# A change to a kernel

A Trainium2 kernel in raw Bass. Each change is traced through the code before it is run; then its result is given, and at the end why.

## The inputs

From the reference program:

~~~python
D_MODEL = 1024
BATCH = 1
SEQ = 512
DEPTH = 1
DEC_BATCH = 8
DEC_SEQ = 4
PAST_LEN = 1024
PAGE_SIZE = 128
D_CONV = D_MODEL // 2
CONV_W = 31
N_HEADS = 16
HEAD_DIM = D_MODEL // N_HEADS
N_KV_HEADS = 4
KV_GROUP = N_HEADS // N_KV_HEADS
IDX_HEADS = 8
IDX_DIM = 64
TOPK_MAX = 256
Q_BLOCK = 128
ROPE_THETA = 500000.0
ROPE_FRAC = 4
PEER_HEADS = 8
PEER_NKEYS = 128
PEER_N_EXPERTS = PEER_NKEYS * PEER_NKEYS
PEER_DQ = 128
PEER_TOPK = 16
PEER_BLOCK = 128
ALPHA = (2.0 * DEPTH) ** 0.25
BETA = (8.0 * DEPTH) ** -0.25
LN_EPS = 1e-5
kernel_name = 'gated_conformer_dsa_peer_decoder_step'
_gather_rows = jax.vmap(lambda a, i: jnp.take(a, i, axis=0))
_drawn_inputs = setup_inputs
def setup_inputs(seed: int = 0) -> dict:
    key = jax.random.key(seed)
    ks = jax.random.split(key, 24)
    n_pages = PAST_LEN // PAGE_SIZE
    n_used = DEC_BATCH * n_pages
    n_pool = n_used + max(1, n_used // 4)
    nrm = lambda k, shape: jax.random.normal(k, shape, dtype=jnp.float32)
    sizes, _ = _proj_layout()
    col_scale = jnp.concatenate([jnp.full((s,), sc, dtype=jnp.float32) for s, sc in
                                 zip(sizes, (1.0, 1.0, 1.0, BETA, 1.0, 1.0, 1.0, 1.0, 1.0))])
    page_table = jax.random.permutation(ks[0], n_pool)[:n_used].reshape(DEC_BATCH, n_pages).astype(jnp.int32)
    return {
        'x_prompt': nrm(ks[1], (BATCH, SEQ, D_MODEL)),
        'x_sample': nrm(ks[2], (DEC_BATCH, DEC_SEQ, D_MODEL)),
        'cache_k': nrm(ks[3], (n_pool, PAGE_SIZE, N_KV_HEADS, HEAD_DIM)),
        'cache_v': nrm(ks[4], (n_pool, PAGE_SIZE, N_KV_HEADS, HEAD_DIM)) * BETA,
        'cache_kidx': nrm(ks[5], (n_pool, PAGE_SIZE, IDX_DIM)),
        'state_conv': nrm(ks[6], (DEC_BATCH, CONV_W - 1, D_CONV)) * 0.5,
        'page_table': page_table,
        'w_in': nrm(ks[7], (D_MODEL, sum(sizes))) * D_MODEL ** -0.5 * col_scale,
        'conv_w': nrm(ks[8], (CONV_W, D_CONV)) * CONV_W ** -0.5,
        'conv_b': nrm(ks[9], (D_CONV,)) * 0.01,
        'conv_ln_g': 1.0 + 0.05 * nrm(ks[10], (D_CONV,)),
        'conv_ln_b': 0.01 * nrm(ks[11], (D_CONV,)),
        'w_conv_out': nrm(ks[12], (D_CONV, D_MODEL)) * D_CONV ** -0.5 * BETA,
        'w_out': nrm(ks[13], (D_MODEL, D_MODEL)) * D_MODEL ** -0.5 * BETA,
        'ln1_g': 1.0 + 0.05 * nrm(ks[14], (D_MODEL,)),
        'ln1_b': 0.01 * nrm(ks[15], (D_MODEL,)),
        'peer_w_query': nrm(ks[16], (D_MODEL, PEER_HEADS, PEER_DQ)) * D_MODEL ** -0.5,
        'peer_keys1': nrm(ks[17], (PEER_HEADS, PEER_NKEYS, PEER_DQ // 2)) * (PEER_DQ // 2) ** -0.5,
        'peer_keys2': nrm(ks[18], (PEER_HEADS, PEER_NKEYS, PEER_DQ // 2)) * (PEER_DQ // 2) ** -0.5,
        'peer_u': nrm(ks[19], (PEER_N_EXPERTS, D_MODEL)) * D_MODEL ** -0.5,
        'peer_v': nrm(ks[20], (PEER_N_EXPERTS, D_MODEL)) * BETA,
        'ln2_g': 1.0 + 0.05 * nrm(ks[21], (D_MODEL,)),
        'ln2_b': 0.01 * nrm(ks[22], (D_MODEL,)),
    }
def setup_inputs(seed=0):
    import zlib
    import numpy as np
    out = dict(_drawn_inputs(seed))
    spreads = {}
    factors = {'conv_b': 4.539, 'conv_ln_b': 6.29, 'ln2_b': 5.67}
    for name, (base, spread) in spreads.items():
        noise = np.random.default_rng([zlib.crc32(name.encode()), seed]).standard_normal(out[name].shape)
        drawn = base * np.exp(spread * noise) if base else spread * noise
        out[name] = __import__('jax').numpy.asarray(drawn.astype(out[name].dtype))
    for name, factor in factors.items():
        out[name] = (out[name] * factor).astype(out[name].dtype)
    return out
~~~

## The kernel

This version passes the check below. Parts that the changes do not touch are left out, as marked.

~~~python
from contextlib import ExitStack
import itertools
import numpy as np
import concourse.bass as bass
from concourse import mybir
F32 = mybir.dt.float32
U32 = mybir.dt.uint32
I32 = mybir.dt.int32
ALU = mybir.AluOpType
ACT = mybir.ActivationFunctionType
AX = mybir.AxisListType
P = 128
D_MODEL = 1024
SEQ = 512
N_TILES = SEQ // P
DEC_BATCH, DEC_SEQ = 8, 4
N_SAMPLE = DEC_BATCH * DEC_SEQ
N_TOKENS = SEQ + N_SAMPLE
PAST_LEN, PAGE = 1024, 128
N_PAGES = PAST_LEN // PAGE
N_POOL = 80
D_CONV, CONV_W = 512, 31
N_HEADS, HEAD_DIM, N_KV = 16, 64, 4
KV_GROUP = N_HEADS // N_KV
D_KV = N_KV * HEAD_DIM
IDX_HEADS, IDX_DIM = 8, 64
# ... lines 27 to 30 left out
PEER_HEADS, PEER_NKEYS, PEER_DQ, PEER_TOPK = 8, 128, 128, 16
SLOTS = PEER_HEADS * PEER_TOPK
# ... lines 33 to 35 left out
IDX_SCALE = (IDX_HEADS * IDX_DIM) ** -0.5
KC = D_MODEL // P
CC = D_CONV // P
# ... lines 39 to 41 left out
Z_A, Z_B = 0, D_CONV
Z_Q = Z_B + D_CONV
Z_K = Z_Q + N_HEADS * HEAD_DIM
Z_QI = Z_K + D_KV
Z_KI = Z_QI + IDX_HEADS * IDX_DIM
Z_V = Z_KI + IDX_DIM
Z_WI = Z_V + D_KV
Z_GC = Z_WI + IDX_HEADS
Z_GA = Z_GC + D_MODEL
Z_COLS = Z_GA + D_MODEL
N_ROT = (Z_V - Z_Q) // HEAD_DIM
HEAD_AT = [(2 * (i // 8) + i % 2) * KV_GROUP + i // 2 % KV_GROUP for i in range(N_HEADS)]
BLK = 512
N_BLK = Z_COLS // BLK
BLK_REST = Z_COLS - N_BLK * BLK
PLACES, W_PLACES, END_PLACES = 11, 6, 8
QUAD, N_QUADS, LONE = 32, 4, 2
CONV_PARAMS = CONV_W + 3
QB = 2 * DEC_SEQ
HALF = P // 2
DEC_PAIRS = DEC_BATCH // 2
S_HEADS = PEER_HEADS // 4
# ... lines 64 to 66 left out
def _build(nc, io, ctx):
# ... lines 68 to 70 left out
        def mark(self, ins):
            ins.then_inc(self.sem, 1)
            self.n += 1
            return self.n
        def until(self, n):
            self.eng.wait_ge(self.sem, n)
        def link(self, ins):
            self.until(self.mark(ins))
    def sb(name, cols, parts=P, dt=F32):
        return ctx.enter_context(nc.sbuf_tensor(name, [parts, cols], dt))
    w_conv_out = sb("w_conv_out_s", CC * D_MODEL)
    w_out = sb("w_out_s", KC * D_MODEL)
    w_query = sb("w_query_s", KC * D_MODEL)
    peer_keys = sb("peer_keys_s", PEER_HEADS * PEER_NKEYS)
    ident = sb("ident_s", P)
    conv_p = sb("conv_p", CC * CONV_PARAMS)
    rope = sb("rope_s", 2 * ROPE_DIM)
    zt = sb("zt", Z_COLS)
    small = sb("small", 944)
    z_stages = sb("z_stages", 2 * BLK)
    z_stage_b = z_stages[:, 0:BLK]
    N_PAIRS, IDX_PAIRS, KV_PAIRS = N_HEADS // 2, IDX_HEADS // 2, N_KV // 2
    keep = sb("keep", KV_PAIRS * SEQ + SEQ + N_TILES * D_KV)
    kT = keep[:, 0:1024]
    kiT = keep[:, 1024:1536]
# ... lines 96 to 99 left out
    soft_score = sb("soft_score", 6 * SEQ)
# ... lines 101 to 104 left out
    conv_acc = sb("conv_acc", D_CONV)
    causal = conv_acc
    U_COLS = CC * (P + CONV_W - 1)
    uah = sb("uah", U_COLS + 2 * D_MODEL)
    uT = uah[:, 0:U_COLS]
    actT = uah[:, U_COLS:U_COLS + D_MODEL]
    late = sb("late", D_MODEL + 4 * SLOTS + 8 * SLOTS)
# ... lines 112 to 121 left out
    bank = [ctx.enter_context(nc.psum_tensor(f"bank{i}", [P, BLK], F32)) for i in range(4)]
    acc = ctx.enter_context(nc.psum_tensor("acc", [P, D_MODEL], F32))
    wide = ctx.enter_context(nc.psum_tensor("wide", [P, D_MODEL], F32))
    s_bank = bank[0:2]
    t_bank = bank[2:4]
    zs = nc.dram_tensor("z_rows", (N_TILES + 1, P, Z_COLS), F32, kind="Internal").ap()
    att_s = nc.dram_tensor("att_sample", (DEC_BATCH, HALF, HEAD_DIM), F32, kind="Internal").ap()
# ... lines 129 to 143 left out
    wou = w_out[:, :].rearrange("p (c n) -> p c n", c=KC)
    wqu = w_query[:, :].rearrange("p (c n) -> p c n", c=KC)
    pk = peer_keys[:, :].rearrange("p (h n) -> p h n", h=PEER_HEADS)
    cp = conv_p[:, :].rearrange("p (c n) -> p c n", c=CC)
# ... lines 148 to 182 left out
    zero = small[:, 816:944]
# ... lines 184 to 199 left out
    def sem(name):
        return ctx.enter_context(nc.semaphore(name))
# ... lines 202 to 213 left out
    z_loaded = sem("z_loaded")
# ... lines 215 to 232 left out
    conv_done = sem("conv_done")
# ... lines 234 to 239 left out
    conv_mm = sem("conv_mm")
# ... lines 241 to 287 left out
    page_in = sem("page_in")
    kidx_in = [sem("kidx_in0"), sem("kidx_in1")]
    v_pages_in = [sem("v_pages_in0"), sem("v_pages_in1")]
    vnew_in = sem("vnew_in")
    w_query_back = sem("w_query_back")
    k_in = [sem("k_in0"), sem("k_in1")]
    s_idx_mm = sem("s_idx_mm")
    s_idx_relu = sem("s_idx_relu")
    s_idx_sum = sem("s_idx_sum")
    s_wsel = sem("s_wsel")
# ... lines 298 to 301 left out
    s_qk = sem("s_qk")
    s_max = sem("s_max")
    s_exp = sem("s_exp")
    s_pt = sem("s_pt")
    s_ptc = sem("s_ptc")
# ... lines 307 to 327 stand in the diff
        j_apart = soft_score[rows, at:at + 2 * 96].rearrange("p (j n) -> p j n", j=2)
# ... lines 329 to 344 stand in the diff
    page_s = small[0:1, 192:192 + DEC_BATCH * N_PAGES].bitcast(I32)
    S_T = N_TILES
    block = ctx.enter_context(nc.Block())
    GROUPS = 6
# ... lines 349 to 390 left out
               (0.497, 485.0), (0.51, 488.0), (0.537, 500.0), (0.541, 501.0), (0.549, 504.0), (0.558, 507.0),
               (0.56, 508.0), (0.618, 532.0), (0.63, 537.0), (0.638, 540.0), (0.648, 543.0), (0.65, 544.0),
               (0.69, 561.0), (0.70, 565.0), (0.71, 568.0), (0.982, 665.0), (1.0, 669.0))
    CLOCK_T = ((0.0, 0.0), (0.012, 10.0), (0.02, 12.0), (0.05, 22.0), (0.09, 36.0), (0.2, 75.0), (0.48, 160.0),
# ... lines 395 to 401 stand in the diff
        start = step_at(t - 1) + FRONT_LAG if t >= 2 else 0.0
        for x in pieces:
            yield start + float(np.interp(x, *zip(*clock)))
# ... lines 405 to 427 left out
    def idx_before(t):
        return sum(IDX_HEADS // heads_per_group(k, IDX_HEADS) for k in range(1, t))
# ... lines 430 to 434 left out
    def loads_of(t):
        return 48 * t + 32
    def rows_stored(t):
# ... lines 438 to 444 stand in the diff
    def dots_before(t):
        return t * SLOTS
    def sums_before(v):
# ... lines 448 to 450 left out
    def homes():
        last, landed, age, order = [None] * PLACES, [0] * PLACES, [0] * PLACES, None
        n_free, n_end = 3 * P // 4, [f for _, f in FETCHES].index(("v", LAST, 0))
        for n, (_, f) in enumerate(FETCHES):
# ... lines 455 to 464 left out
    HOMES = dict(homes())
# ... lines 466 to 485 left out
        while any(x.at is not None for x in strands):
# ... lines 487 to 490 left out
        for _ in merge(*pieces):
            pass
    @block.sync
    def _(sp):
# ... lines 495 to 499 left out
        def weight_half(slot, k, lo, hi):
            i, rows = block_of(k)[0], chunk_rows(k)
            src = io["w_in"][i][:, rows, lo:hi] if i < N_BLK else io["w_in_rest"]
# ... lines 503 to 537 left out
        def front(t):
# ... lines 539 to 547 left out
            if t == LAST:
                sp.wait_ge(u_ready, t + 1)
                sp.dma_start(io["conv_prompt"], zt[P - (CONV_W - 1):P, Z_A:Z_A + D_CONV]).then_inc(rows_out, 16)
# ... lines 551 to 554 left out
            sp.dma_start(io["k_prompt"][t], zt[:, Z_K:Z_K + D_KV]).then_inc(rows_out, 16)
            sp.dma_start(io["v_prompt"][t], zt[:, Z_V:Z_V + D_KV]).then_inc(rows_out, 16)
            sp.dma_start(io["kidx_prompt"][t], zt[:, Z_KI:Z_KI + IDX_DIM]).then_inc(rows_out, 16)
            if t == 1:
                yield 0.25
                sp.wait_ge(z_stored_b[0], blocks_stored(N_BLK + 1, 0) - 16)
                sp.dma_start(zt[:, Z_EARLY:], zs[1, :, Z_EARLY:]).then_inc(z_rest_in, 16)
# ... lines 562 to 564 left out
        def finish(t, params, y):
# ... lines 566 to 579 left out
            else:
                for j in range(N_QUADS):
                    rows, m = slice(QUAD * j, QUAD * j + N_SAMPLE // N_QUADS), N_SAMPLE // N_QUADS
                    sp.dma_start(io["y_sample"][m * j:m * (j + 1), :], y[rows, :]).then_inc(y_stored, 16)
# ... lines 584 to 596 stand in the diff
            tile_loads(S_T, n)
# ... lines 598 to 613 stand in the diff
                         io["state_conv"][:, DEC_SEQ:, :]).then_inc(rows_out, 16)
            sp.wait_ge(roped, S_T + 1)
# ... lines 616 to 628 stand in the diff
                for r in range(2):
                    for g in range(N_KV):
                        rows = slice(N_HEADS * g, N_HEADS * (g + 1))
# ... lines 632 to 660 stand in the diff
            for b in range(DEC_BATCH):
                rows = att_s[b].rearrange("(h q) d -> q h d", q=DEC_SEQ)
                dst = zt[b * DEC_SEQ:(b + 1) * DEC_SEQ, Z_Q:Z_Q + D_MODEL].rearrange("q (h d) -> q h d", h=N_HEADS)
                sp.dma_start(dst, rows).then_inc(scratch_in, 16)
            norm_loads(S_T, n, io["x_rows"][S_T, 0:n, :])
        run(first_pass(), second_pass(), *(timed(front(t), t) for t in range(N_TILES)), timed(front_sample(), S_T),
            *(finish(t, ln2_soft, soft[:, 0:D_MODEL]) for t in range(LAST - 1)), finish(LAST - 1, ln2_ring, y_ring))
        n = N_SAMPLE
# ... lines 669 to 684 left out
    def _(pool):
        for dst in (uT, kT, kiT, vrows):
            nc.gpsimd.memset(dst, 0.0).then_inc(s_zero, 1)
        nc.gpsimd.memset(zero, 0.0).then_inc(s_zero, 1)
        for dst, src in ((ident, "ident"), (conv_p, "conv_params")):
            pool.dma_start(dst[:, :], io[src]).then_inc(consts_in, 16)
# ... lines 691 to 693 left out
        def fetch(f, table, numbers):
            place, _, previous = HOMES[f]
# ... lines 696 to 713 left out
        for ready, dst, src in ((6, w_conv_out, "w_conv_out"), (12, w_out, "w_out"), (18, peer_keys, "peer_keys"),
                                (18, w_query, "w_query")):
            pool.wait_ge(w_used, ready)
            pool.dma_start(dst[:, :], io[src]).then_inc(weights_in[src], 16)
        for _, (table, tile, number) in FETCHES:
# ... lines 719 to 731 left out
    def _(act):
        chain = Chain(act, act_chain)
# ... lines 734 to 754 left out
        def store_blocks():
            for g in range(N_TARGETS * (N_BLK + 1)):
                i, j = g // N_TARGETS, g % N_TARGETS
                sample = j == N_TARGETS - 1
                width = width_of(i)
# ... lines 760 to 783 left out
        def copy_group(g, dst, src):
            act.wait_ge(transposed, g + 1)
            nc.scalar.copy(dst, src).then_inc(t_copied, 1)
# ... lines 787 to 849 left out
        def attention(t, lo, hi):
# ... lines 851 to 853 left out
            def exp(g):
                act.wait_ge(maxed, before + g + 1)
                for k in range(per):
                    at, cols = g * per + k, slice(k * seen, (k + 1) * seen)
# ... lines 858 to 910 left out
        def rectified(t):
            seen, per = (t + 1) * P, heads_per_group(t, IDX_HEADS)
            for g in range(IDX_HEADS // per):
                yield AT_IDX + 0.005 * per * g + 0.001
                act.wait_ge(idx_mm, idx_before(t) + g + 1)
                if g >= 2:
                    act.wait_ge(idx_used, (t - 1) * IDX_HEADS + per * (g - 1))
                nc.scalar.activation(sc2[:, g % 2, 0:per * seen], s_bank[g % 2][:, 0:per * seen],
                                     ACT.Relu).then_inc(idx_relu, 1)
        def front_sample():
# ... lines 921 to 934 stand in the diff
            act.wait_ge(transposed, base + 5)
            for c in range(CC):
                last = nc.scalar.copy(smp_uT[:, c, :, CONV_W - 1:],
# ... lines 938 to 961 stand in the diff
                    act.wait_ge(s_qk, p)
                for r in range(2):
                    new = slice((2 * p + r) * DEC_SEQ, (2 * p + r + 1) * DEC_SEQ)
                    for half in range(2):
                        rows = slice(HEAD_DIM * half, HEAD_DIM * (half + 1))
                        last = nc.scalar.copy(query_block(rows, r, half), smp_qall[rows, :, :, new])
                last.then_inc(s_qbd, 1)
            yield AT_S_ATT - 0.02
            queries_of(0)
            for p in range(DEC_PAIRS):
# ... lines 972 to 981 left out
                for j, (src, lo, hi) in enumerate(((t_bank[1], 0, 4), (wide[:, 0:BLK], 4, 8))):
                    yield at + (0.42 + 0.05 * j) * S_ATT_STEP
                    act.wait_ge(s_pt, p * 3 + j + 1)
                    if j == 0 and p:
                        act.wait_ge(s_pv, p)
                    nc.scalar.copy(smp_pt[:, lo:hi, :], src[:, :].rearrange("p (t n) -> p t n", t=4)).then_inc(s_ptc, 1)
                act.wait_ge(s_pt, p * 3 + 3)
# ... lines 989 to 997 stand in the diff
            act.wait_ge(dotted, dots_before(v) + n)
            nc.scalar.activation(gelu_a[:, 0:n], dots[:, 0:n], ACT.Gelu).then_inc(gelued, 1)
        def weights(v):
# ... lines 1001 to 1003 left out
            acc_v = wide if v == S_T else acc
            nc.scalar.copy(wT[:, 0:tokens(v)], acc_v[:, 0:tokens(v)]).then_inc(wT_ready, 1)
# ... lines 1006 to 1039 left out
    def _(pe):
        def first_pass():
            pe.wait_ge(xT_in, 16)
            for h in range(N_HALVES):
                i, half = block_of(h)
                lo, hi = needed(i)
                width, chunks = hi - lo, KC // 2 if h < 2 * N_BLK else KC
# ... lines 1047 to 1058 left out
        def second_pass():
            x = (xT_1, xT_2, xT_3, xT_s)
            for k in range(N_HALVES):
                i, half = block_of(k)
                width, chunks = width_of(i), KC // 2 if k < 2 * N_BLK else KC
# ... lines 1064 to 1088 left out
        def indices_T(u, n):
            pe.wait_ge(routed, heads_routed(u))
            if u == S_T:
                for k in range(N_QUADS):
                    rows = slice(QUAD * k, QUAD * (k + 1))
# ... lines 1094 to 1098 left out
        def transpose_group(dst, parts, n, width):
            for i, part in enumerate(parts):
                last = nc.tensor.transpose(dst[0:width, i * n:(i + 1) * n], part, ident[0:n, 0:n])
            last.then_inc(transposed, 1)
# ... lines 1103 to 1116 left out
        def conv(t, n):
# ... lines 1118 to 1136 left out
            if t == 0:
                pe.wait_ge(weights_in["w_conv_out"], 16)
            yield from product(wide, n, cy3, wco, CC, conv_mm, conv_at(0.51, n), conv_at(0.537, n))
        def tail(t, n):
# ... lines 1141 to 1147 left out
            yield from product(wide, n, aT3, wou, KC, out_mm, tail_at(0.56, n), tail_at(0.618, n))
            yield tail_at(0.638, n)
            pe.wait_ge(h_ready, t + 1)
            halves(h_of[t % 2], n, h_trans)
            yield tail_at(0.648, n)
            pe.wait_ge(h_copied, 2 * t + 2)
            if t == 0:
# ... lines 1155 to 1161 stand in the diff
                        yield tail_at(0.65 + 0.02 * r + 0.0025 * c, n)
                    last = nc.tensor.matmul(s_bank[r][0:n, :], aT3[:, c, 0:n], wqu[:, c, r * BLK:(r + 1) * BLK],
                                            start=(c == 0), stop=(c == KC - 1))
                last.then_inc(pq_mm, 1)
# ... lines 1166 to 1170 left out
            for j in range(2 if t == S_T else 0):
                rows = slice(64 * j, 64 * j + 64)
# ... lines 1173 to 1179 left out
            for j in range(0 if t == S_T else 4):
                rows = slice(64 * (j % 2), 64 * (j % 2) + 64)
# ... lines 1182 to 1210 left out
        def front(t):
            first = groups_before(t)
            pairs = lambda col, k: [zt[:, col + P * i:col + P * (i + 1)] for i in range(k)]
            def index_keys():
                ki = zt[:, Z_KI:Z_KI + IDX_DIM]
# ... lines 1216 to 1252 left out
        def attention(t, at, lo, hi):
# ... lines 1254 to 1279 left out
            for g in range(n_groups):
# ... lines 1281 to 1292 left out
                if t and g == n_groups // 2:
                    pe.wait_ge(conv_done, t + 1)
# ... lines 1295 to 1303 left out
        def front_sample():
            n = N_SAMPLE
            base = groups_before(N_TILES)
            yield 0.02
            indices_T(LAST, P)
# ... lines 1309 to 1319 stand in the diff
            pe.wait_ge(t_copied, base + 3)
            transpose_group(t_bank[0], [zt[0:n, Z_A + P * c:Z_A + P * (c + 1)] for c in range(CC)], n, P)
            yield 0.04
# ... lines 1323 to 1353 stand in the diff
                        yield at + step * i
                    if i == 2 and p:
                        pe.wait_ge(s_ptc, 3 * p)
                    for j in range(3):
                        for r in range(2):
                            b, rows = 2 * p + r, slice(HALF * r, HALF * (r + 1))
# ... lines 1360 to 1366 stand in the diff
                                                    skip_group_check=True)
                last.then_inc(s_qk, 1)
            yield AT_S_ATT - 0.02
            pe.wait_ge(s_bias, 1)
            yield from scores(0, AT_S_ATT - 0.02, 0.005)
            for p in range(DEC_PAIRS):
                at = AT_S_ATT + p * S_ATT_STEP
                yield at + 0.4 * S_ATT_STEP
                pe.wait_ge(s_exp, p + 1)
                for dst, lo in ((t_bank[1], 0), (wide, 4)):
                    for j in range(4):
                        last = nc.tensor.transpose(dst[:, j * P:(j + 1) * P], smp_p[:, (lo + j) * P:(lo + j + 1) * P],
                                                   ident[:, :])
                    last.then_inc(s_pt, 1)
                nc.tensor.transpose(t_bank[0][0:DEC_SEQ, P:2 * P], smp_p[:, PAST_LEN:], ident[:, :]).then_inc(s_pt, 1)
                if p + 1 < DEC_PAIRS:
                    yield at + 0.5 * S_ATT_STEP
# ... lines 1384 to 1391 stand in the diff
                for j in range(N_PAGES + 1):
                    for r in range(2):
                        rows, values = (P, smp_v[r][:, j, :]) if j < N_PAGES else (DEC_SEQ, smp_vnew[:, 2 * p + r, :])
                        last = nc.tensor.matmul(wide[HALF * r:HALF * (r + 1), BLK:BLK + D_KV],
                                                smp_pt[0:rows, j, HALF * r:HALF * (r + 1)], values, start=(j == 0),
                                                stop=(j == N_PAGES), skip_group_check=True)
                last.then_inc(s_pv, 1)
            yield from tail(S_T, n)
        def weights_T(v):
# ... lines 1401 to 1406 left out
            if v == S_T:
                pe.wait_ge(h_rows_in, 16 * N_QUADS)
                for k in range(N_QUADS):
                    rows = slice(QUAD * k, QUAD * (k + 1))
# ... lines 1411 to 1413 left out
            else:
                nc.tensor.transpose(acc_v[:, 0:P], w_v, ident[:, :]).then_inc(w_trans, 1)
            pe.wait_ge(alpha_ready, 1)
            pe.wait_ge(wT_ready, v + 1)
            for half in range(2):
                last = nc.tensor.matmul(acc_v[:, half * BLK:(half + 1) * BLK], alpha_id,
                                        h_of[v % 2][:, half * BLK:(half + 1) * BLK], start=True, stop=False,
                                        skip_group_check=True)
            last.then_inc(h_added, 1)
        def expert_pair(v, i):
# ... lines 1424 to 1426 left out
            for k in (i, i + 1):
                place, landed, _ = HOMES["v", v, k]
# ... lines 1429 to 1455 left out
    def _(dve):
        chains = [Chain(dve, x) for x in dve_chain]
        ln2 = Chain(dve, ln2_chain)
        V = nc.vector
# ... lines 1460 to 1489 left out
        def norm(chain, dst, src, n, width, number, second=False):
# ... lines 1491 to 1591 left out
        def taps(t, lo, hi):
            chain, last = chains[t], [0] * CC
            for k in range(CONV_W):
# ... lines 1595 to 1597 left out
                for c in range(CC):
                    src = uT3[:, c, k:k + P]
                    if k == 0:
                        ins = V.tensor_scalar(ca3[:, c, :], src, cp[:, c, 0:1], cp[:, c, CONV_W:CONV_W + 1], ALU.mult,
                                              ALU.add)
                    else:
                        chain.until(last[c])
                        ins = V.scalar_tensor_tensor(ca3[:, c, :], src, cp[:, c, k:k + 1], ca3[:, c, :], ALU.mult,
# ... lines 1606 to 1619 left out
        def attention(t, lo, hi):
# ... lines 1621 to 1623 left out
            for g in range(n_groups):
# ... lines 1625 to 1628 left out
                for k in range(per):
                    h, cols = g * per + k, slice(k * seen, (k + 1) * seen)
# ... lines 1631 to 1634 left out
                heads = slice(g * per, (g + 1) * per)
# ... lines 1636 to 1642 left out
        def front(t):
# ... lines 1644 to 1646 left out
            if t == 0:
# ... lines 1648 to 1653 left out
                V.nop().then_inc(conv_done, 1)
            else:
# ... lines 1656 to 1660 left out
                for x in range(IDX_HEADS):
# ... lines 1662 to 1665 left out
                    V.scalar_tensor_tensor(score[:, 0:seen], sc2[:, g % 2, k * seen:(k + 1) * seen], wi_s[:, h:h + 1],
                                           causal[:, 0:seen] if x == 0 else score[:, 0:seen], ALU.mult,
                                           ALU.add).then_inc(idx_used, 1)
                    dve.wait_ge(idx_used, (t - 1) * IDX_HEADS + x + 1)
# ... lines 1670 to 1676 left out
            V.tensor_tensor(zt[:, Z_Q:Z_Q + D_MODEL].rearrange("p (h d) -> p h d", h=N_HEADS),
                            wide[:, :].rearrange("p (h d) -> p h d", h=N_HEADS),
                            row_inv[:, :].unsqueeze(2).to_broadcast([P, N_HEADS, HEAD_DIM]),
                            ALU.mult).then_inc(att_ready, 1)
            yield from conv(t, P)
            yield from tail(t, P)
# ... lines 1683 to 1715 stand in the diff
            yield from merge(conv(S_T, n),
                             (take_top(chain, smp_score, TOPK_SAMPLE // 8, AT_S_TOPK + 0.001, AT_S_ATT - 0.02)))
            chain.link(V.tensor_scalar(smp_score, smp_score, TAKEN_LIMIT, MASKED, ALU.is_gt, ALU.mult))
            new = smp_score[:, PAST_LEN:]
            V.tensor_tensor(new, new, smp_causal, ALU.add).then_inc(s_bias, 1)
            def maximum(b):
                dve.wait_ge(s_qk, b + 1)
                V.tensor_reduce(smp_stat[:, 0:1], s_bank[0][:, :], AX.X, ALU.max)
# ... lines 1724 to 1726 left out
                V.tensor_scalar(smp_stat[:, 4:5], smp_stat[:, 3:4], -ATT_SCALE, None, ALU.mult).then_inc(s_max, 1)
            yield AT_S_ATT
            maximum(0)
            for p in range(DEC_PAIRS):
# ... lines 1731 to 1738 left out
                dve.wait_ge(s_pv, p + 1)
                if p:
                    dve.wait_ge(s_rows, 128 * p)
                V.tensor_scalar(smp_o, wide[:, BLK:BLK + D_KV], smp_stat[:, 9:10], None, ALU.mult).then_inc(s_o, 1)
            yield AT_S_TAIL
            dve.wait_ge(scratch_in, 16 * DEC_BATCH)
# ... lines 1745 to 1752 left out
        def dot(t, s):
            place, landed, _ = HOMES["u", t, s]
# ... lines 1755 to 1802 left out
def kernel(**inputs):
# ... lines 1804 to 1825 left out
    keys = np.concatenate([a["peer_keys1"].transpose(2, 0, 1), a["peer_keys2"].transpose(2, 0, 1)], 0)
# ... lines 1827 to 1834 left out
    choose = (n[None, None, :] == batch[None, :, None] * DEC_SEQ + (n % DEC_SEQ)[:, None, None]).astype(f)
# ... lines 1836 to 1883 left out
    io = {}
    for name, array in arrays.items():
        io[name] = nc.dram_tensor(name, array.shape, mybir.dt.from_np(array.dtype), kind="ExternalInput").ap()
    for name, shape in outputs.items():
        io[name] = nc.dram_tensor(name, shape, F32, kind="ExternalOutput").ap()
# ... lines 1889 to 1902 left out
~~~

## The check

Each version is built for the chip and then run in the instruction-level simulator with its race detector on. The run must end, and the outputs must be finite and agree with the reference within bounds. A version can fail by a data race, a semaphore race, a deadlock, NaN or inf, wrong values, a read of memory that it has not written, or a refusal by the build. The simulator fills memory that was never written with NaN and refuses most reads of bytes that still belong to an earlier tile.

## Change 1, to the kernel above

~~~diff
--- before.py
+++ after.py
@@ -307,21 +307,25 @@
     s_pv = sem("s_pv")
     s_o = sem("s_o")
     s_rows = sem("s_rows")
-    s_new = sem("s_new")
+    s_wi = sem("s_wi")
+    s_wit = sem("s_wit")
     s_zero = sem("s_zero")
     K_COLS = L_SAMPLE
-    kv_buf = w_query[:, :].rearrange("p (i n) -> p i n", i=2)
-    smp_k = [kv_buf[:, i, 0:2 * PAST_LEN].rearrange("p (j n) -> p j n", j=2) for i in range(2)]
-    smp_v = [kv_buf[:, i, 2 * PAST_LEN:].rearrange("p (t n) -> p t n", t=N_PAGES) for i in range(2)]
+    KV_COLS = PAST_LEN * D_KV // P
+    key_units = [w_query[:, 0:2 * KV_COLS], w_conv_out[:, :]]
+    smp_k = [[u[:, r * KV_COLS:(r + 1) * KV_COLS] for r in range(2)] for u in key_units]
+    smp_k4 = [[x.rearrange("p (t j n) -> p j t n", t=N_PAGES, j=2) for x in u] for u in smp_k]
+    smp_v = [w_query[:, (2 + r) * KV_COLS:(3 + r) * KV_COLS].rearrange("p (t n) -> p t n", t=N_PAGES) for r in range(2)]
     smp_vnew = zt[0:DEC_SEQ, 0:DEC_BATCH * D_KV].rearrange("p (b n) -> p b n", b=DEC_BATCH)
-    smp_kinew = kiT[0:IDX_DIM, 0:32]
+    smp_kinew = kiT[:, 0:32]
     smp_knew = kiT[:, 32:96].rearrange("p (j n) -> p j n", j=2)
     smp_e = vrows[0:N_SAMPLE, :].rearrange("p (b n) -> p b n", b=DEC_BATCH)
     smp_p = soft_score[:, 0:K_COLS]
-    smp_ki = [soft_score[0:IDX_DIM, K_COLS:K_COLS + PAST_LEN], keep[0:IDX_DIM, 0:PAST_LEN]]
-    smp_wb = [soft_score[0:N_SAMPLE, 2056 + 32 * i:2088 + 32 * i] for i in range(2)]
-    smp_qi = [soft_score[0:IDX_DIM, 2120 + 32 * i:2152 + 32 * i].rearrange("p (h n) -> p h n", h=IDX_HEADS)
-              for i in range(2)]
+    smp_ki = [soft_score[:, K_COLS:K_COLS + PAST_LEN], keep[:, 0:PAST_LEN]]
+    smp_wi = soft_score[0:N_SAMPLE, 2056:2184]
+    smp_wb = [conv_acc[:, P + 32 * r:P + 32 * (r + 1)] for r in range(2)]
+    smp_sel = conv_acc[:, P + 64:2 * P].rearrange("p (r n) -> p r n", r=2)
+    smp_taps = soft_score[:, 2560:2560 + 2 * DEC_BATCH * CONV_W].rearrange("p (c b k) -> p c b k", c=2, b=DEC_BATCH)
     smp_qbd = soft_score[:, 2184:2440].rearrange("p (r j n) -> p r j n", r=2, j=2)
     def query_block(rows, r, half):
         at = 2184 + P * r + N_HEADS * half
@@ -329,16 +333,13 @@
         return j_apart[:, :, 0:N_HEADS].rearrange("p j (h q) -> p j h q", q=DEC_SEQ)
     smp_o = conv_acc[:, 256:512]
     smp_score = uah[0:N_SAMPLE, 0:K_COLS]
-    smp_relu = [late[0:N_SAMPLE, 0:BLK], late[0:N_SAMPLE, BLK:2 * BLK], uah[0:N_SAMPLE, K_COLS:K_COLS + DEC_SEQ]]
+    smp_relu = [late[:, 0:BLK], late[:, BLK:2 * BLK], uah[:, K_COLS:K_COLS + DEC_SEQ]]
     smp_uTf = queries[:, 0:CC * DEC_BATCH * 34]
     smp_uT = smp_uTf.rearrange("p (c b n) -> p c b n", c=CC, b=DEC_BATCH)
-    smp_qiT = kiT[0:IDX_DIM, 96:352]
+    smp_qiT = kiT[:, 96:352]
     smp_pt = queries[:, 0:1152].rearrange("p (t n) -> p t n", t=N_PAGES + 1)
     smp_qall = queries[:, 1152:1472].rearrange("p (j h n) -> p j h n", j=2, h=KV_GROUP)
-    smp_choose = zt[0:N_SAMPLE, Z_B:Z_B + 256]
-    smp_sel = smp_choose.rearrange("p (b n) -> p b n", b=DEC_BATCH)
     smp_causal = small[0:N_SAMPLE, 168:168 + DEC_SEQ]
-    smp_wi = small[0:N_SAMPLE, 160:168]
     smp_stat = small[:, 176:190]
     smp_acc3 = conv_acc[:, 0:CC * N_SAMPLE].rearrange("p (c b n) -> p c b n", c=CC, b=DEC_BATCH)
     smp_acc = conv_acc[:, 0:CC * N_SAMPLE].rearrange("p (c n) -> p c n", c=CC)
@@ -395,7 +396,7 @@
                (0.497, 165.0), (0.51, 168.0), (0.537, 177.0), (0.541, 178.0), (0.549, 181.0), (0.558, 185.0),
                (0.56, 186.0), (0.618, 204.0), (0.63, 209.0), (0.638, 212.0), (0.648, 215.0), (0.65, 216.0),
                (0.69, 234.0), (0.70, 238.0), (0.71, 241.0), (0.982, 340.0), (1.0, 344.0))
-    CLOCK_S = ((0.0, 0.0), (0.04, 35.0), (0.21, 120.0), (0.48, 230.0), (0.84, 335.0), (1.18, 405.0), (1.3, 420.0))
+    CLOCK_S = ((0.0, 0.0), (0.04, 32.0), (0.21, 72.0), (0.48, 190.0), (0.84, 300.0), (1.18, 370.0), (1.3, 385.0))
     FRONT_LAG, FINISH_LAG, LN2_LAG = 103.0, 318.0, 20.0
     def timed(pieces, t):
         clock = (CLOCK_0, CLOCK_1)[t] if t < 2 else CLOCK_T if t < S_T else CLOCK_S
@@ -438,7 +439,8 @@
         return 48 * t + 48 + (16 if t == LAST else 0) if t < S_T else 48 * N_TILES + 16 + 80
     AT_IDX, AT_TOPK, AT_ATT, AT_TAIL, AT_PEER = 0.05, 0.09, 0.20, 0.48, 0.71
     AT_S_SUM, AT_S_TOPK, AT_S_ATT, AT_S_TAIL, AT_S_END = 0.04, 0.21, 0.48, 0.84, 1.18
-    S_IDX_STEP = (AT_S_TOPK - AT_S_SUM) / DEC_BATCH
+    S_ROUNDS, S_PER_ROUND = 2, 4
+    S_IDX_STEP = (AT_S_TOPK - AT_S_SUM) / S_ROUNDS
     S_ATT_STEP = (AT_S_TAIL - AT_S_ATT) / (DEC_PAIRS + 0.2)
     def tokens(v):
         return N_SAMPLE if v == S_T else P
@@ -584,13 +586,15 @@
         def page(b, j):
             at = b * N_PAGES + j
             return sp.value_load(page_s[0:1, at:at + 1], min_val=0, max_val=N_POOL - 1)
-        def index_pages(b):
-            pages = [page(b, j) for j in range(N_PAGES)]
-            if b >= 2:
-                sp.wait_ge(s_idx_mm, b - 1)
-            for j in range(N_PAGES):
-                sp.dma_start(smp_ki[b % 2][:, j * PAGE:(j + 1) * PAGE],
-                             io["kidx_T"][pages[j]]).then_inc(kidx_in[b % 2], 16)
+        def index_pages(r):
+            if r:
+                sp.wait_ge(s_idx_mm, r)
+            for k in range(S_PER_ROUND):
+                pages = [page(S_PER_ROUND * r + k, j) for j in range(N_PAGES)]
+                rows = slice(IDX_DIM * (k % 2), IDX_DIM * (k % 2) + IDX_DIM)
+                for j in range(N_PAGES):
+                    sp.dma_start(smp_ki[k // 2][rows, j * PAGE:(j + 1) * PAGE],
+                                 io["kidx_T"][pages[j]]).then_inc(kidx_in[r], 16)
         def front_sample():
             n = N_SAMPLE
             yield 0.0
@@ -598,16 +602,14 @@
             sp.dma_start(smp_causal, io["causal_sample"]).then_inc(z_loaded, 16)
             sp.dma_start(smp_uTf, io["state_T"]).then_inc(page_in, 16)
             sp.dma_start(vrows[0:n, :], io["spread"]).then_inc(page_in, 16)
-            for h in range(IDX_HEADS):
-                sp.dma_start(smp_wi[h * DEC_SEQ:(h + 1) * DEC_SEQ, :],
-                             zs[S_T, 0:n, Z_WI + h].rearrange("(b q) -> q b", q=DEC_SEQ),
-                             allow_slow_non_contiguous=True).then_inc(page_in, 16)
             sp.wait_ge(table_in, 16)
             sp.wait_ge(y_stored, 16 * (N_TILES - 2))
-            for b in range(2):
-                index_pages(b)
+            index_pages(0)
             sp.wait_ge(u_ready, S_T + 1)
-            sp.dma_start(smp_choose, io["choose"]).then_inc(page_in, 16)
+            for k in range(S_PER_ROUND):
+                sp.dma_start(smp_sel[N_SAMPLE * k:N_SAMPLE * (k + 1)],
+                             io["choose"].rearrange("p (r k n) -> p r k n", r=S_ROUNDS,
+                                                    k=S_PER_ROUND)[:, :, k, :]).then_inc(page_in, 16)
             sp.dma_start(io["conv_sample"][:, CONV_W - 1 - DEC_SEQ:, :],
                          zt[0:n, Z_A:Z_A + D_CONV]).then_inc(rows_out, 16)
             sp.dma_start(io["conv_sample"][:, 0:CONV_W - 1 - DEC_SEQ, :],
@@ -616,13 +618,12 @@
             sp.dma_start(io["k_sample"], zt[0:n, Z_K:Z_K + D_KV]).then_inc(rows_out, 16)
             sp.dma_start(io["v_sample"], zt[0:n, Z_V:Z_V + D_KV]).then_inc(rows_out, 16)
             sp.dma_start(io["kidx_sample"], zt[0:n, Z_KI:Z_KI + IDX_DIM]).then_inc(rows_out, 16)
-            for b in range(2, DEC_BATCH):
-                yield AT_S_SUM + (b - 1) * S_IDX_STEP
-                index_pages(b)
+            yield AT_S_SUM + 0.3 * S_IDX_STEP
+            index_pages(1)
             yield AT_S_TOPK + 0.01
             sp.wait_ge(rows_out, rows_stored(S_T))
             sp.wait_ge(t_copied, groups_before(N_TILES) + 5)
-            sp.wait_ge(s_wsel, DEC_BATCH)
+            sp.wait_ge(s_wit, 1)
             sp.dma_start(smp_vnew, zs[S_T, 0:n, Z_V:Z_V + D_KV].rearrange("(b q) n -> q b n", q=DEC_SEQ)).then_inc(vnew_in, 16)
             def store_pair(p):
                 sp.wait_ge(s_o, p + 1)
@@ -632,29 +633,33 @@
                         sp.dma_start(att_s[2 * p + r, rows, :],
                                      smp_o[HALF * r + rows.start:HALF * r + rows.stop,
                                            HEAD_DIM * g:HEAD_DIM * (g + 1)]).then_inc(s_rows, 16)
-            for p in range(DEC_PAIRS):
-                if p:
-                    yield AT_S_ATT + (p - 0.6) * S_ATT_STEP
-                pages = [[page(2 * p + r, j) for j in range(N_PAGES)] for r in range(2)]
-                if p:
-                    sp.wait_ge(s_qk, p)
+            def load_keys(p):
                 for r in range(2):
+                    pages = [page(2 * p + r, j) for j in range(N_PAGES)]
                     for j in range(N_PAGES):
-                        sp.dma_start(smp_k[r][:, :, j * PAGE:(j + 1) * PAGE],
-                                     io["cache_kT"][pages[r][j]].rearrange("p (j n) -> p j n", j=2)).then_inc(k_in[r], 16)
-                if p:
-                    yield AT_S_ATT + (p + 0.0) * S_ATT_STEP
-                    sp.wait_ge(s_pv, p)
+                        sp.dma_start(smp_k[p % 2][r][:, j * D_KV:(j + 1) * D_KV],
+                                     io["cache_kT"][pages[j]]).then_inc(k_in[p % 2], 16)
+            def load_values(p):
                 for r in range(2):
+                    pages = [page(2 * p + r, j) for j in range(N_PAGES)]
                     for j in range(N_PAGES):
-                        sp.dma_start(smp_v[r][:, j, :], io["cache_v"][pages[r][j]]).then_inc(v_pages_in[r], 16)
-                if p:
-                    store_pair(p - 1)
-            yield AT_S_ATT + (DEC_PAIRS - 0.6) * S_ATT_STEP
-            sp.wait_ge(s_qk, DEC_PAIRS)
-            for r in range(2):
-                cols = slice(2 * r * D_MODEL * 2, (2 * r + 1) * D_MODEL * 2)
-                sp.dma_start(w_query[:, cols], io["w_query"][:, cols]).then_inc(w_query_back, 16)
+                        sp.dma_start(smp_v[r][:, j, :], io["cache_v"][pages[j]]).then_inc(v_pages_in[p % 2], 16)
+            load_keys(0)
+            load_values(0)
+            yield AT_S_TOPK + 0.14
+            sp.wait_ge(conv_mm, S_T + 1)
+            load_keys(1)
+            for p in range(DEC_PAIRS - 1):
+                yield AT_S_ATT + (p + 0.3) * S_ATT_STEP
+                sp.wait_ge(s_qk, p + 1)
+                if p + 2 < DEC_PAIRS:
+                    load_keys(p + 2)
+                else:
+                    sp.dma_start(w_query[:, 0:2 * KV_COLS], io["w_query"][:, 0:2 * KV_COLS]).then_inc(w_query_back, 16)
+                yield AT_S_ATT + (p + 0.9) * S_ATT_STEP
+                sp.wait_ge(s_pv, p + 1)
+                load_values(p + 1)
+                store_pair(p)
             yield AT_S_TAIL - 0.01
             store_pair(DEC_PAIRS - 1)
             sp.wait_ge(s_rows, 128 * DEC_PAIRS)
@@ -921,14 +926,15 @@
             n = N_SAMPLE
             yield 0.0
             gates(S_T, n)
-            act.wait_ge(page_in, 16 * 11)
+            act.wait_ge(page_in, 16 * 2)
             base = groups_before(N_TILES)
             yield 0.025
             transposed_indices(LAST, P)
             copy_group(base, smp_knew, t_bank[0][:, 0:2 * n].rearrange("p (j n) -> p j n", j=2))
-            copy_group(base + 1, smp_kinew, t_bank[1][0:IDX_DIM, 0:n])
+            copy_group(base + 1, smp_kinew, t_bank[1][:, 0:n])
             yield 0.03
-            copy_group(base + 2, smp_qiT, t_bank[0][0:IDX_DIM, 0:IDX_HEADS * n])
+            copy_group(base + 2, smp_qiT.rearrange("p (b h q) -> p h b q", b=DEC_BATCH, h=IDX_HEADS),
+                       t_bank[0][:, 0:IDX_HEADS * n].rearrange("p (h b q) -> p h b q", h=IDX_HEADS, b=DEC_BATCH))
             act.wait_ge(s_zero, 6)
             copy_group(base + 3, smp_qall[:, :, :, 0:n],
                        t_bank[1][:, 0:8 * n].rearrange("p (j h n) -> p j h n", j=2, h=KV_GROUP))
@@ -938,24 +944,16 @@
                                       t_bank[0][:, c * n:(c + 1) * n].rearrange("p (b q) -> p b q", b=DEC_BATCH))
             last.then_inc(t_copied, 1)
             act.wait_ge(t_copied, base + 5)
-            act.sem_inc(s_idx_sum, 2)
-            act.sem_inc(s_idx_relu, 1)
-            qi_all = smp_qiT.rearrange("p (h n) -> p h n", h=IDX_HEADS)
-            for b in range(DEC_BATCH):
-                new = slice(b * DEC_SEQ, (b + 1) * DEC_SEQ)
-                yield AT_S_SUM + b * S_IDX_STEP
-                if b >= 2:
-                    act.wait_ge(s_idx_mm, b - 1)
-                nc.scalar.copy(smp_qi[b % 2], qi_all[:, :, new]).then_inc(s_new, 1)
-                yield AT_S_SUM + (b + 0.3) * S_IDX_STEP
-                act.wait_ge(s_idx_mm, b + 1)
-                act.wait_ge(s_idx_sum, b + 2)
-                if b == 0:
+            for r in range(S_ROUNDS):
+                yield AT_S_SUM + (r + 0.3) * S_IDX_STEP
+                act.wait_ge(s_idx_mm, r + 1)
+                if r:
+                    act.wait_ge(s_idx_sum, r)
+                else:
                     act.wait_ge(h_added, N_TILES - 1)
-                nc.scalar.activation(smp_relu[0], s_bank[0][0:n, :], ACT.Relu)
-                nc.scalar.activation(smp_relu[1], s_bank[1][0:n, :], ACT.Relu)
-                nc.scalar.activation(smp_relu[2], t_bank[0][0:n, 0:DEC_SEQ],
-                                     ACT.Relu).then_inc(s_idx_relu, 1)
+                nc.scalar.activation(smp_relu[0], s_bank[0][:, :], ACT.Relu)
+                nc.scalar.activation(smp_relu[1], s_bank[1][:, :], ACT.Relu)
+                nc.scalar.activation(smp_relu[2], t_bank[0][:, 0:DEC_SEQ], ACT.Relu).then_inc(s_idx_relu, 1)
             yield from conv(S_T, n)
             def queries_of(p):
                 if p:
@@ -989,9 +987,7 @@
                 nc.scalar.copy(smp_pt[0:DEC_SEQ, 8, :], t_bank[0][0:DEC_SEQ, P:2 * P]).then_inc(s_ptc, 1)
             yield AT_S_TAIL - 0.005
             act.wait_ge(s_pv, DEC_PAIRS)
-            for r in range(2):
-                cols = slice((2 * r + 1) * D_MODEL * 2, (2 * r + 2) * D_MODEL * 2)
-                act.dma_start(w_query[:, cols], io["w_query"][:, cols]).then_inc(w_query_back, 16)
+            act.dma_start(w_query[:, 2 * KV_COLS:], io["w_query"][:, 2 * KV_COLS:]).then_inc(w_query_back, 16)
             yield from tail(S_T, n)
         def activations(v):
             n = Q_SLOTS if v == S_T else SLOTS
@@ -1155,7 +1151,7 @@
                 pe.wait_ge(weights_in["w_query"], 16)
                 pe.wait_ge(weights_in["peer_keys"], 16)
             if n == N_SAMPLE:
-                pe.wait_ge(w_query_back, 64)
+                pe.wait_ge(w_query_back, 32)
             for r in range(2):
                 for c in range(KC):
                     if c % 2 == 0:
@@ -1309,11 +1305,16 @@
             pe.wait_ge(roped, S_T + 1)
             transpose_group(t_bank[0], [zt[0:n, Z_K + P * j:Z_K + P * (j + 1)] for j in range(2)], n, P)
             pe.wait_ge(eT_ready, S_T)
-            transpose_group(t_bank[1], [zt[0:n, Z_KI:Z_KI + IDX_DIM]], n, IDX_DIM)
+            upper = slice(IDX_DIM, 2 * IDX_DIM)
+            ki, heads = zt[0:n, Z_KI:Z_KI + IDX_DIM], [zt[0:n, Z_QI + IDX_DIM * h:Z_QI + IDX_DIM * (h + 1)]
+                                                       for h in range(IDX_HEADS)]
+            nc.tensor.matmul(t_bank[1][upper, 0:n], ki, ident[0:n, 0:n], start=True, stop=True)
+            transpose_group(t_bank[1], [ki], n, IDX_DIM)
             yield 0.028
             pe.wait_ge(t_copied, base + 1)
-            transpose_group(t_bank[0], [zt[0:n, Z_QI + IDX_DIM * h:Z_QI + IDX_DIM * (h + 1)] for h in range(IDX_HEADS)],
-                            n, IDX_DIM)
+            for h in range(IDX_HEADS):
+                nc.tensor.matmul(t_bank[0][upper, h * n:(h + 1) * n], heads[h], ident[0:n, 0:n], start=True, stop=True)
+            transpose_group(t_bank[0], heads, n, IDX_DIM)
             pe.wait_ge(t_copied, base + 2)
             transpose_group(t_bank[1], [zt[0:n, Z_Q + P * j:Z_Q + P * (j + 1)] for j in range(8)], n, P)
             yield 0.034
@@ -1323,31 +1324,34 @@
             pe.wait_ge(t_copied, base + 5)
             spans = ((s_bank[0], wide[:, 0:BLK], 0, BLK), (s_bank[1], wide[:, BLK:], BLK, BLK),
                      (t_bank[0], t_bank[1], 2 * BLK, DEC_SEQ))
-            for _, dst, col, width in spans:
-                start_from = (zero[0:n, 0:n], wou[0:n, 0, 0:BLK]) if width == BLK else (ident[0:n, 0:n], smp_causal)
-                nc.tensor.matmul(dst[0:n, 0:width], *start_from, start=True, stop=False, skip_group_check=True)
-            for b in range(DEC_BATCH):
-                new = slice(b * DEC_SEQ, (b + 1) * DEC_SEQ)
-                yield AT_S_SUM + (b + 0.1) * S_IDX_STEP
-                pe.wait_ge(s_idx_relu, b + 1)
-                pe.wait_ge(kidx_in[b % 2], 128 * (b // 2) + 128)
-                pe.wait_ge(s_new, b + 1)
+            pe.wait_ge(s_wi, 1)
+            nc.tensor.matmul(wide[:, BLK:BLK + n], smp_wi, ident[0:n, 0:n], start=True, stop=True).then_inc(s_wit, 1)
+            nc.tensor.matmul(t_bank[1][0:n, 0:DEC_SEQ], ident[0:n, 0:n], smp_causal, start=True, stop=False,
+                             skip_group_check=True)
+            for r in range(S_ROUNDS):
+                yield AT_S_SUM + (r + 0.1) * S_IDX_STEP
+                pe.wait_ge(kidx_in[r], 16 * S_PER_ROUND * N_PAGES)
+                if r:
+                    pe.wait_ge(s_idx_relu, r)
                 for src, _, col, width in spans:
-                    last = nc.tensor.matmul(src[0:n, 0:width], smp_qi[b % 2].rearrange("p h q -> p (h q)"),
-                                            smp_ki[b % 2][:, col:col + width] if width == BLK else smp_kinew[:, new],
-                                            start=True, stop=True)
+                    for k in range(S_PER_ROUND):
+                        b, rows = S_PER_ROUND * r + k, slice(IDX_DIM * (k % 2), IDX_DIM * (k % 2) + IDX_DIM)
+                        keys = smp_ki[k // 2][rows, col:col + width] if width == BLK else \
+                            smp_kinew[rows, b * DEC_SEQ:(b + 1) * DEC_SEQ]
+                        last = nc.tensor.matmul(src[n * k:n * (k + 1), 0:width], smp_qiT[rows, n * b:n * (b + 1)], keys,
+                                                start=True, stop=True, skip_group_check=True)
                 last.then_inc(s_idx_mm, 1)
-                yield AT_S_SUM + (b + 0.5) * S_IDX_STEP
-                pe.wait_ge(s_idx_relu, b + 2)
-                pe.wait_ge(s_wsel, b + 1)
+                yield AT_S_SUM + (r + 0.5) * S_IDX_STEP
+                pe.wait_ge(s_idx_relu, r + 1)
+                pe.wait_ge(s_wsel, r + 1)
                 for (_, dst, _, width), rectified in zip(spans, smp_relu):
-                    last = nc.tensor.matmul(dst[0:n, 0:width], smp_wb[b % 2], rectified, start=False,
-                                            stop=False, skip_group_check=True)
+                    last = nc.tensor.matmul(dst[0:n, 0:width], smp_wb[r], rectified,
+                                            start=(r == 0 and width == BLK), stop=(r == S_ROUNDS - 1),
+                                            skip_group_check=True)
                 last.then_inc(s_idx_sum, 1)
             yield from conv(S_T, n)
             def scores(p, at, step):
-                for r in range(2):
-                    pe.wait_ge(k_in[r], 128 * p + 128)
+                pe.wait_ge(k_in[p % 2], 256 * (p // 2) + 256)
                 pe.wait_ge(s_qbd, p + 1)
                 for i, (dst, _, col, width) in enumerate(spans):
                     if i:
@@ -1360,7 +1364,7 @@
                             if j == 0:
                                 lhs, rhs = smp_e[:, b, 0:HALF], smp_score[:, col:col + width]
                             elif width == BLK:
-                                lhs, rhs = smp_qbd[:, r, j - 1, :], smp_k[r][:, j - 1, col:col + width]
+                                lhs, rhs = smp_qbd[:, r, j - 1, :], smp_k4[p % 2][r][:, j - 1, col // PAGE:(col + width) // PAGE, :]
                             else:
                                 lhs, rhs = smp_qbd[:, r, j - 1, :], smp_knew[:, j - 1, b * DEC_SEQ:(b + 1) * DEC_SEQ]
                             last = nc.tensor.matmul(dst[rows, 0:width], lhs, rhs, start=(j == 0), stop=(j == 2),
@@ -1384,8 +1388,7 @@
                     yield from scores(p + 1, at + 0.5 * S_ATT_STEP, 0.1 * S_ATT_STEP)
                 yield at + 0.8 * S_ATT_STEP
                 pe.wait_ge(s_ptc, p * 3 + 3)
-                for r in range(2):
-                    pe.wait_ge(v_pages_in[r], 128 * p + 128)
+                pe.wait_ge(v_pages_in[p % 2], 256 * (p // 2) + 256)
                 pe.wait_ge(vnew_in, 16)
                 if p:
                     pe.wait_ge(s_o, p)
@@ -1683,33 +1686,30 @@
         def front_sample():
             n, chain = N_SAMPLE, chains[S_T]
             yield 0.0
+            dve.wait_ge(z_loaded, loads_of(S_T))
+            V.tensor_copy(smp_wi.rearrange("p (k h q) -> p k h q", k=S_PER_ROUND, h=IDX_HEADS),
+                          zt[0:n, Z_WI:Z_WI + IDX_HEADS].unsqueeze(1).unsqueeze(3).to_broadcast(
+                              [n, S_PER_ROUND, IDX_HEADS, DEC_SEQ])).then_inc(s_wi, 1)
             rotate(S_T, n)
             yield 0.04
-            dve.wait_ge(page_in, 16 * 11)
+            dve.wait_ge(s_wit, 1)
+            dve.wait_ge(page_in, 16 * (2 + S_PER_ROUND))
+            for r in range(S_ROUNDS):
+                V.scalar_tensor_tensor(smp_wb[r], wide[:, BLK:BLK + n], IDX_SCALE, smp_sel[:, r, :], ALU.mult,
+                                       ALU.mult).then_inc(s_wsel, 1)
             dve.wait_ge(t_copied, groups_before(N_TILES) + 5)
-            def weights_of(b):
-                dve.wait_ge(s_idx_sum, b + 1)
-                V.tensor_scalar(smp_wb[b % 2], smp_sel[:, b, :], smp_wi[:, b:b + 1], IDX_SCALE, ALU.mult,
-                                ALU.mult).then_inc(s_wsel, 1)
-            m = [0] * CC
-            for k in range(CONV_W):
-                if k % 4 == 0:
-                    yield AT_S_SUM + k // 4 * S_IDX_STEP
-                    weights_of(k // 4)
-                elif k % 2 == 0:
-                    yield AT_S_SUM + k / 4 * S_IDX_STEP
-                for c in range(CC):
-                    src, dst = smp_uT[:, c, :, k:k + DEC_SEQ], smp_acc3[:, c]
-                    if k == 0:
-                        ins = V.tensor_scalar(dst, src, cp[:, c, 0:1], cp[:, c, CONV_W:CONV_W + 1], ALU.mult, ALU.add)
-                    else:
-                        chain.until(m[c])
-                        ins = V.scalar_tensor_tensor(dst, src, cp[:, c, k:k + 1], dst, ALU.mult, ALU.add)
-                    m[c] = chain.mark(ins)
-            chain.until(max(m))
-            V.nop().then_inc(conv_done, 1)
+            for x in range(2 * DEC_SEQ):
+                c, q = x // DEC_SEQ * 2, x % DEC_SEQ
+                yield AT_S_SUM + 0.01 + x * 0.05 * S_IDX_STEP
+                chain.link(V.tensor_tensor(smp_taps, smp_uT[:, c:c + 2, :, q:q + CONV_W],
+                                           cp[:, c:c + 2, 0:CONV_W].unsqueeze(2).to_broadcast([P, 2, DEC_BATCH, CONV_W]),
+                                           ALU.mult))
+                m = chain.mark(V.tensor_reduce(smp_acc3[:, c:c + 2, :, q], smp_taps, AX.X, ALU.add))
+            chain.until(m)
+            V.tensor_tensor(smp_acc, smp_acc, cp[:, :, CONV_W:CONV_W + 1].to_broadcast([P, CC, n]),
+                            ALU.add).then_inc(conv_done, 1)
             yield AT_S_TOPK
-            dve.wait_ge(s_idx_sum, DEC_BATCH + 2)
+            dve.wait_ge(s_idx_sum, S_ROUNDS)
             chain.mark(V.tensor_copy(smp_score[:, 0:2 * BLK], wide[0:n, :]))
             chain.link(V.tensor_copy(smp_score[:, 2 * BLK:], t_bank[1][0:n, 0:DEC_SEQ]))
             V.nop().then_inc(s_summed_out, 1)
~~~

### Trace

1. The hunks, in order.
 - Names: `s_new` becomes `s_wi`/`s_wit`. Keys move to `w_query[:, 0:4096]` and `w_conv_out`, values to `w_query[:, 4096:]`. `smp_ki`, `smp_relu`, `smp_qiT` and `smp_kinew` widen to 128 rows. `smp_wi` moves to `soft_score` 2056:2184. `smp_wb`, `smp_sel` move to `conv_acc` 128:256. `smp_taps` is `soft_score` 2560:3056.
 - Constants: `CLOCK_S`, `S_ROUNDS` 2, `S_PER_ROUND` 4.
 - Sync: `index_pages` by round, `choose` in four DMAs, new `load_keys`/`load_values`, one restore DMA.
 - Scalar: `page_in` wait of 32, full-height copies, two rectify rounds, one restore DMA.
 - Tensor: upper-half transposes, the `smp_wi` transpose into `wide[:, BLK:BLK+n]`, two rounds of index matmuls, `smp_k4` operands, `w_query_back` 32.
 - Vector: builds `smp_wi`, then `smp_wb` from PSUM, then the taps by multiply and reduce.

2. Are the key and value buffers safe? `KV_COLS` = 1024·256/128 = 2048. Unit 0 is `w_query` 0:4096, values are 4096:8192, unit 1 is the 4096 columns of `w_conv_out`. In the loop, p=0 waits `s_qk` 1 and loads pair 2 in unit 0. p=1 waits `s_qk` 2 and loads pair 3 in unit 1. p=2 waits `s_qk` 3 and restores 0:4096, after pair 2 was scored. Each pair raises `k_in[p % 2]` by 16·16 = 256, so the waits are 256, 256, 512, 512. Pair 2's loads start only after pair 0's scores, which had seen the full 256. Values go the same way through `s_pv`. The restore gives 16+16 = 32. Unit 1's first load waits `conv_mm` S_T+1; `product`'s counting is left out. The order holds on the printed lines.

3. Is the score operand laid out right? A page occupies 256 columns as (j, n), and `smp_k4` reads it as p j t n. For col 0, pages 0:4; for col 512, pages 4:8, each 4·128 = 512 columns. That equals the bank width.

4. Do the index matmuls compute the old products? For round r, k: b = 4r+k, rows 0:64 or 64:128 on both operands, output partitions 32k:32k+32. `smp_qiT` is stored (b h q), so `n*b:n*(b+1)` is 32 columns (h q). The two row tiles share a bank but never a quadrant: k=0..3 write quadrants 0..3. The Trainium skill (PSUM) gives `first_mm` clearing per bank × quadrant, so no output clears another. The upper half of the new keys (`smp_kinew`) and of the queries (`smp_qiT`) comes from a matmul by identity to partitions 64:128. PE matmuls complete in order, so the increment on the later transpose covers it.

5. Are the weights right? `smp_wi` is [32 tokens, (k h q)], and its matmul by `ident` puts wi[token, h] on row (k h q). `smp_sel[32k+p, r, :]` holds `choose[p, 4r+k, :]`, nonzero where token = 4b+q. The product is the old weight. One PSUM tensor input and one SBUF input is legal on VectorE.

6. Taps: for c = 0, 2 and q = 0..3, `q:q+31` ends at 34, within the 34 columns. `smp_taps` has 2·8·31 = 496 columns, ending at 3056 < 3072. Each multiply is linked, the reduce is followed by a later DVE write to the taps; the bias add waits the last mark. DVE's queue is FIFO, and the previous reduce's outputs are disjoint. Values close.

7. `kidx_in[r]`: 4·8 DMAs give 512, and the wait is 16·4·8 = 512. Round 1 loads wait `s_idx_mm` 1. `s_idx_relu` and `s_idx_sum` go 1, 2. Rectify round 1 waits `s_idx_sum` 1 before rewriting `smp_relu`. No cycle: PE `s_wit` needs `s_wi`, which DVE issues before `rotate`.

8. `page_in`: two DMAs (32) for `smp_uTf` and `vrows`, then four for `choose` (total 96). ScalarE waits only 32. The `choose` DMAs wait `u_ready`. Could early increments of `choose` meet 32 while one of the first two is unfinished? The Trainium skill (DMA) says two DMAs sharing one semaphore can do this. The removed wait was for the full 176. This is a possible semaphore race, though `z_loaded` in the printed code also puts the `smp_causal` load after `tile_loads` on one count, so the checker may accept order on one queue. It stays open as a second candidate.

9. Who holds bank `wide[:, BLK:]`? PE writes `wide[:, BLK:BLK + n]` and raises `s_wit` to 1. DVE waits it and runs twice `V.scalar_tensor_tensor(smp_wb[r], wide[:, BLK:BLK + n], ...)`, each raising `s_wsel`. So `s_wsel` = 1 says that the first read is over; the second read of the same columns ends only at 2.
 Round 0 on PE: `kidx_in[0]`, the `src` matmuls, `s_idx_relu` 1, `s_wsel` 1. Then the second span writes `wide[0:n, BLK:]` with `start=(r == 0 and width == BLK)`, that is start=True over columns 512:1024 of partitions 0:32. The overlap is columns 512:544, partitions 0:32, which the r=1 instruction reads for `smp_wb[1]`.

10. Does another wait close it? `s_idx_relu` 1 comes from ScalarE after `s_idx_mm` 1 and `h_added` N_TILES-1, and neither depends on DVE's second weight instruction. `kidx_in[0]` comes from DMAs gated by the table, `y_stored` and older work. `s_wsel` 2 is awaited by PE only at r=1, after the round 0 write. PE has no later DVE semaphore between. The wait `s_wsel` 1 does not order the second read. A late read would take index sums in place of wi, and the skill (PSUM) also makes a PE write and DVE read of one bank × quadrant at once a collision.

11. Forecast weighing: step 9 is an unordered read and write of one PSUM bank whose every wait is printed. Step 8 is a weaker competitor and depends on how one queue's increments are judged. Arithmetic, layouts and counts otherwise close. The likeliest first failure is a data race on `wide[0:32, 512:544]`.

Verdict before the run: it fails with a data race (chance of passing: 10 in 100).

### Result

The version failed with a semaphore race.

~~~text
SemaphoreRace: SP (I-655) increments semaphore 208:page_in from 32 to 48 and is not ordered after Activation (I-8394)'s wait for it >= 32, which can be met by SP (I-202) (incremented it to 16), SP (I-203) (incremented it to 32) and also by SP (I-203) (incremented it to 32) and this update: on hardware the wait may pass after either.
~~~

## Trying a fix

Step 8 found it: I-202 and I-203 raise `page_in` to 32, and I-655, a `choose` load, raises it to 48 unordered against Activation's wait, I-8394. The `choose` loads need their own semaphore. Step 9's race is mended too: PE must await `s_wsel` 2.

~~~diff
--- before.py
+++ after.py
@@ -310,4 +310,5 @@
     s_wi = sem("s_wi")
     s_wit = sem("s_wit")
+    choose_in = sem("choose_in")
     s_zero = sem("s_zero")
     K_COLS = L_SAMPLE
@@ -610,5 +611,5 @@
                 sp.dma_start(smp_sel[N_SAMPLE * k:N_SAMPLE * (k + 1)],
                              io["choose"].rearrange("p (r k n) -> p r k n", r=S_ROUNDS,
-                                                    k=S_PER_ROUND)[:, :, k, :]).then_inc(page_in, 16)
+                                                    k=S_PER_ROUND)[:, :, k, :]).then_inc(choose_in, 16)
             sp.dma_start(io["conv_sample"][:, CONV_W - 1 - DEC_SEQ:, :],
                          zt[0:n, Z_A:Z_A + D_CONV]).then_inc(rows_out, 16)
@@ -1344,5 +1345,5 @@
                 yield AT_S_SUM + (r + 0.5) * S_IDX_STEP
                 pe.wait_ge(s_idx_relu, r + 1)
-                pe.wait_ge(s_wsel, r + 1)
+                pe.wait_ge(s_wsel, S_ROUNDS)
                 for (_, dst, _, width), rectified in zip(spans, smp_relu):
                     last = nc.tensor.matmul(dst[0:n, 0:width], smp_wb[r], rectified,
@@ -1694,5 +1695,6 @@
             yield 0.04
             dve.wait_ge(s_wit, 1)
-            dve.wait_ge(page_in, 16 * (2 + S_PER_ROUND))
+            dve.wait_ge(page_in, 16 * 2)
+            dve.wait_ge(choose_in, 16 * S_PER_ROUND)
             for r in range(S_ROUNDS):
                 V.scalar_tensor_tensor(smp_wb[r], wide[:, BLK:BLK + n], IDX_SCALE, smp_sel[:, r, :], ALU.mult,
~~~

`page_in` now ends at 32, which both waits name, and `choose_in` ends at 64. Both weight reads finish before PE overwrites `wide[0:32, 512:544]`; the second read needs nothing from PE beyond `s_wit`, so no cycle arises. One more semaphore is likely within the limit. The main risk is a fault hidden so far, in the early write of `smp_wi`, the new places in `conv_acc` or the `conv_mm` count, which rest on left-out lines. Chance of passing: 66 in 100.

The patched version failed with a data race.

~~~text
RaceCondition: Single-core race (core 0)
WRITE(soft_score) without proper synchronization with prior op READ(soft_score) which is DVE instruction #2307, but this WRITE is only synchronized with DVE instructions through #2306.
Prior Instruction I-16403 : DVE TensorReduce wait:S[dve_chain4]>=2 out=[dt.float32@conv_acc_set:[[512, 128], [4, 16]]] in=[dt.float32@soft_score_set+2560:[[3072, 128], [31, 16], [1, 31]]] op=AluOpType.add axis=AxisListType.X  update:S[dve_chain4]++1
Current Instruction I-16404 : DVE TensorTensor out=[dt.float32@soft_score_set+2560:[[3072, 128], [1, 496]]] in=[dt.float32@queries_set+1:[[1536, 128], [34, 16], [1, 31]], dt.float32@conv_p_set:[[136, 128], [34, 2], [0, 8], [1, 31]]] op=AluOpType.mult  update:S[dve_chain4]++1
~~~

### A second try, on top of the first

The `page_in` fault is gone; another that it hid now shows. I-16403 is the `V.tensor_reduce` of a taps pass: it reads `smp_taps`, `soft_score` from column 2560. I-16404 is the next pass's multiply, which writes those same 496 columns. The reduce is only marked with `chain.mark`, and nothing waits for that mark before the next multiply, so the write is ordered through DVE #2306 but not #2307. Step 6 leaned on DVE's queue, which the check does not accept here. All eight passes share the one buffer, so every reduce needs a wait behind it. Linking the reduce supplies that, also for the last pass, where it takes the place of `chain.until(m)` before the bias add. A second taps buffer would only move the reuse one pass further.

~~~diff
--- before.py
+++ after.py
@@ -1707,6 +1707,5 @@
                                            cp[:, c:c + 2, 0:CONV_W].unsqueeze(2).to_broadcast([P, 2, DEC_BATCH, CONV_W]),
                                            ALU.mult))
-                m = chain.mark(V.tensor_reduce(smp_acc3[:, c:c + 2, :, q], smp_taps, AX.X, ALU.add))
-            chain.until(m)
+                chain.link(V.tensor_reduce(smp_acc3[:, c:c + 2, :, q], smp_taps, AX.X, ALU.add))
             V.tensor_tensor(smp_acc, smp_acc, cp[:, :, CONV_W:CONV_W + 1].to_broadcast([P, CC, n]),
                             ALU.add).then_inc(conv_done, 1)
~~~

Each multiply now follows the finished reduce, and the bias add follows the last one, with `chain` still counting every mark once. The waits are on DVE's own earlier work, so they cannot deadlock. The run got as far as the first taps reuse, so the semaphore split holds so far. The risk left is in later parts: the `conv_mm` wait before `load_keys(1)`, whose counting is left out, the two key units, and the final values. Chance of passing: 72 in 100.

The patched version passed the check.

The run confirms that the three edits together pass; it was not made on a chip. The `s_wsel` hunk was never tested alone. The check requires a wait between each reduce and the next multiply; no run shows that a chip needs it. "A second taps buffer would only move the reuse one pass further" is false: the next multiply's `chain.link` also counts the earlier reduce's mark, so alternating buffers would be ordered.

## Why change 1 failed

The deciding rule: an increment that a wait did not count, but that could stand in for one that it did, must be ordered after that wait, or after the increments that it counted. The `choose` DMAs were ordered after neither. The Trainium skill (DMA) gives the hardware ground: each of up to 16 engines adds 1, so a later DMA's early completions can fill in for an earlier one's missing ones. The kernel before had 2 + 8 + 1 = 11 DMAs and waited `16 * 11`, the total.

The second fault's rule: a buffer that a DVE instruction has read may be rewritten, by a later DVE instruction that does not itself read it, only once that read is known to be over, and the check wants a wait or an explicit drain for that. Before the change no scratch buffer stood between the taps; each tap after the first updated `smp_acc3` behind `chain.until(m[c])`.

By the skill page a chip can be harmed by the first fault: a late part of `state_T` could land over Activation's copies into `smp_uT`. No run measured how often.

The trace in hindsight. Step 8 reached the cause and its counts (32, 96, 176) are right, but it left the question open because "the checker may accept order on one queue". The comparison with `z_loaded` was not checked: the printed wait is `loads_of(S_T)` = 48·4 + 32 = 224, apparently a total, whereas 32 of 96 is a partial count. The skill page cited there already denies completion order per issuing engine. Step 11 then ranked this below the PSUM finding.

Steps 9 and 10 hold on the printed lines: `pe.wait_ge(s_wsel, r + 1)` leaves the second read of `wide[:, BLK:BLK + n]` unordered with the round 0 write. No run reported that fault; the patched version waits `S_ROUNDS` there.

Step 6 rested the next multiply's write of `smp_taps`, after the previous reduce's read, on the queue being FIFO. The run of the first try refused exactly that, and the patched version links each reduce.

To carry over. When a change lowers a wait on a DMA semaphore, recount every increment on it. If the new threshold is below the total, look for a wait that holds the remaining DMAs back until after the waiter has passed, or until the counted DMAs have completed; one issuing queue does neither. When it reuses a scratch buffer on one engine, look for a wait whose count includes the last read as well.
